# A change to a kernel

A Trainium2 kernel in Tile. Each change is traced through the code before it is run; then its result is given, and at the end why.

## The inputs

From the reference program:

~~~python
D_MODEL = 1024
BATCH = 1
SEQ = 512
DEPTH = 2
CHUNK = 64
N_MIXERS = 2
N_A_LAYERS = (DEPTH + 1) // 2
N_B_LAYERS = DEPTH // 2
PLE_DIM = 256
FFN_HIDDEN = 2816
ML_HEADS = 4
ML_DQK = D_MODEL // 4
ML_DV = D_MODEL // 2
ML_INNER = ML_HEADS * ML_DV
ML_QK = ML_HEADS * ML_DQK
ML_CONV = 4
ML_IN_COLS = 2 * ML_QK + 2 * ML_INNER + 2 * ML_HEADS
GM_BLOCK = 128
GM_GROUPS = 8
GM_WIDTH = 2 * D_MODEL
GM_GDIM = GM_WIDTH // GM_GROUPS
DN_ALPHA = (2.0 * DEPTH) ** 0.25
DN_BETA = (8.0 * DEPTH) ** -0.25
LN_EPS = 1e-5
kernel_name = 'hybrid_mlstm_gmlp_macaron_deepnorm'
_drawn_inputs = setup_inputs
def setup_inputs(seed: int = 0) -> dict:
    key = jax.random.key(seed)
    ks = jax.random.split(key, 32)
    nrm = lambda k, shape: jax.random.normal(k, shape, jnp.float32)
    D, F = D_MODEL, FFN_HIDDEN
    ml_b_in = 0.02 * nrm(ks[8], (N_A_LAYERS, ML_IN_COLS))
    ml_b_in = ml_b_in.at[:, -ML_HEADS:].add(jnp.linspace(3.0, 6.0, ML_HEADS, dtype=jnp.float32))
    return {
        'x': nrm(ks[0], (BATCH, SEQ, D)),
        'p': nrm(ks[1], (DEPTH, BATCH, SEQ, PLE_DIM)),
        'ln_g': 1.0 + 0.02 * nrm(ks[2], (DEPTH, 4, D)),
        'ln_b': 0.02 * nrm(ks[3], (DEPTH, 4, D)),
        'ffn1_wgu': nrm(ks[4], (DEPTH, D, 2 * F)) * D ** -0.5,
        'ffn1_wd': nrm(ks[5], (DEPTH, F, D)) * (F ** -0.5 * DN_BETA),
        'ffn2_wgu': nrm(ks[6], (DEPTH, D, 2 * F)) * D ** -0.5,
        'ffn2_wd': nrm(ks[7], (DEPTH, F, D)) * (F ** -0.5 * DN_BETA),
        'ml_w_in': nrm(ks[9], (N_A_LAYERS, D, ML_IN_COLS)) * D ** -0.5,
        'ml_b_in': ml_b_in,
        'ml_conv': nrm(ks[10], (N_A_LAYERS, ML_CONV, 2 * ML_QK)) * ML_CONV ** -0.5,
        'ml_norm_g': 1.0 + 0.02 * nrm(ks[11], (N_A_LAYERS, ML_INNER)),
        'ml_w_out': nrm(ks[12], (N_A_LAYERS, ML_INNER, D)) * (ML_INNER ** -0.5 * DN_BETA),
        'gm_w_in': nrm(ks[13], (N_B_LAYERS, D, 2 * GM_WIDTH)) * D ** -0.5,
        'gm_b_in': 0.02 * nrm(ks[14], (N_B_LAYERS, 2 * GM_WIDTH)),
        'gm_vn_g': 1.0 + 0.02 * nrm(ks[15], (N_B_LAYERS, GM_WIDTH)),
        'gm_vn_b': 0.02 * nrm(ks[16], (N_B_LAYERS, GM_WIDTH)),
        'gm_ws': nrm(ks[17], (N_B_LAYERS, GM_GROUPS, GM_BLOCK, GM_BLOCK)) * GM_BLOCK ** -0.5,
        'gm_bs': 1.0 + 0.02 * nrm(ks[18], (N_B_LAYERS, GM_GROUPS, GM_BLOCK)),
        'gm_w_out': nrm(ks[19], (N_B_LAYERS, GM_WIDTH, D)) * (GM_WIDTH ** -0.5 * DN_BETA),
        'ple_wp': nrm(ks[20], (DEPTH, PLE_DIM, D)) * (PLE_DIM ** -0.5 * DN_BETA),
        'ple_wg': nrm(ks[21], (DEPTH, D, D)) * D ** -0.5,
        'ple_bg': 0.02 * nrm(ks[22], (DEPTH, D)),
    }
def setup_inputs(seed=0):
    import zlib
    import numpy as np
    out = dict(_drawn_inputs(seed))
    spreads = {}
    factors = {'ml_norm_g': 23.067,
     'gm_b_in': 7.543,
     'gm_vn_g': 37.043,
     'gm_vn_b': 39.154,
     'gm_bs': 34.094,
     'ple_bg': 24.51}
    for name, (base, spread) in spreads.items():
        noise = np.random.default_rng([zlib.crc32(name.encode()), seed]).standard_normal(out[name].shape)
        drawn = base * np.exp(spread * noise) if base else spread * noise
        out[name] = __import__('jax').numpy.asarray(drawn.astype(out[name].dtype))
    for name, factor in factors.items():
        out[name] = (out[name] * factor).astype(out[name].dtype)
    return out
~~~

## The kernel

This version passes the check below. Parts that the changes do not touch are left out, as marked.

~~~python
from collections import deque
from contextlib import ExitStack
import concourse.bass as bass
import concourse.tile as tile
from concourse import mybir
from concourse.masks import make_identity
from concourse._compat import with_exitstack
F32 = mybir.dt.float32
F32R = mybir.dt.float32r
AF = mybir.ActivationFunctionType
OP = mybir.AluOpType
PSUM = bass.MemoryType.PSUM
DRAM = bass.MemoryType.DRAM
P = 128
D = 1024
KB = D // P
SEQ = 512
TB = SEQ // P
DEPTH = 2
HID = 2816
HB = HID // P
HEADS = 4
DQK = 256
DV = 512
QK = HEADS * DQK
INNER = HEADS * DV
HV = DV // 2
CONV = 4
GW = 2 * D
GRP = 8
PLE = 256
ALPHA = (2.0 * DEPTH) ** 0.25
EPS = 1e-5
NEG = -1e30
RAW_BUFS = 3
W_BUFS = 6
class Weights:
    def __init__(self, nc, raw_pool, split_pool):
        self.nc, self.raw_pool = nc, raw_pool
        self.pools = {"main": split_pool, "rows": None}
        self.loads, self.order = [], []
        self.left, self.raws = [], []
        self.next_split = 0
        self.ready = deque()
        self.free = {"main": W_BUFS, "rows": 0}
        self.held = []
    def add(self, *loads, kind="main"):
        first = len(self.loads)
        self.loads.extend(ap for ap, _ in loads)
        self.left.extend(len(views) for _, views in loads)
        for i in range(len(loads[0][1])):
            self.order.extend((first + j, views[i], kind) for j, (_, views) in enumerate(loads))
    def load(self):
        j = len(self.raws)
        if j >= len(self.loads) or (j >= RAW_BUFS and self.left[j - RAW_BUFS]):
            return False
        ap = self.loads[j]
        _, a, b = ap.shape
        raw = self.raw_pool.tile([P, 2048], F32, name="wraw", tag="wraw")
        raw = raw[:, :a * b].rearrange("p (a b) -> p a b", a=a)
        self.nc.sync.dma_start(raw, ap)
        self.raws.append(raw)
        return True
    def fill(self, most=1000):
        while most and self.next_split < len(self.order):
            j, view, kind = self.order[self.next_split]
            if not self.free[kind]:
                return
            while len(self.raws) <= j:
                self.load()
            raw = self.raws[j][view]
            shape = list(raw.shape)
            hi = self.pools[kind].tile(shape, F32R, name="whi", tag="whi")
            lo = self.pools[kind].tile(shape, F32R, name="wlo", tag="wlo")
            self.nc.scalar.activation(hi, raw, AF.Copy)
            self.nc.vector.tensor_sub(lo, raw, hi.bitcast(F32))
            self.ready.append((hi, lo))
            self.free[kind] -= 1
            self.next_split += 1
            self.left[j] -= 1
            most -= 1
            while self.load():
                pass
    def take(self):
        while not self.ready:
            self.refill()
        return self.ready.popleft()
    def release(self, n=1, kind="main", later=False):
        if later:
            self.held.extend([kind] * n)
        else:
            self.free[kind] += n
            self.fill()
    def refill(self, n=1):
        for kind in self.held[:n]:
            self.free[kind] += 1
        del self.held[:n]
        self.fill()
    def open_rows(self, pool, n):
        self.pools["rows"], self.free["rows"] = pool, n
@with_exitstack
def hybrid_trunk(ctx: ExitStack, tc, x, p, ln_g, ln_b, ffn1_wgu, ffn1_wd, ffn2_wgu, ffn2_wd,
                 ml_w_in, ml_b_in, ml_conv, ml_norm_g, ml_w_out,
                 gm_w_in, gm_b_in, gm_vn_g, gm_vn_b, gm_ws, gm_bs, gm_w_out,
                 ple_wp, ple_wg, ple_bg, out):
    nc = tc.nc
    ctx.enter_context(tc.manual_schedule())
    const = ctx.enter_context(tc.tile_pool(name="const", bufs=1))
    raw_pool = ctx.enter_context(tc.tile_pool(name="raw", bufs=RAW_BUFS))
    split_pool = ctx.enter_context(tc.tile_pool(name="split", bufs=W_BUFS))
    act = ctx.enter_context(tc.tile_pool(name="act", bufs=1))
    tmp = ctx.enter_context(tc.tile_pool(name="tmp", bufs=4))
    small = ctx.enter_context(tc.tile_pool(name="small", bufs=4))
    ps_up = ctx.enter_context(tc.tile_pool(name="ps_up", bufs=4, space=PSUM))
    ps_dn = ctx.enter_context(tc.tile_pool(name="ps_dn", bufs=4, space=PSUM))
    dram = ctx.enter_context(tc.tile_pool(name="dram", bufs=1, space=DRAM))
    mm = nc.tensor.matmul
    vec, sca, pool = nc.vector, nc.scalar, nc.gpsimd
    def mm3(ps, st, mv, start, stop):
        mm(ps, st[0], mv[0], start=start, stop=False)
        mm(ps, st[0], mv[1], start=False, stop=False)
        mm(ps, st[1], mv[0], start=False, stop=stop)
    def split(hi, lo, src):
        sca.activation(hi, src, AF.Copy)
        vec.tensor_sub(lo, src, hi.bitcast(F32))
    def up_bank(name):
        return ps_up.tile([P, 512], F32, name=name, tag="up")
    def dn_bank(name):
        return ps_dn.tile([P, 512], F32, name=name, tag="dn")
    def tmp_tile(name):
        return tmp.tile([P, 512], F32, name=name, tag="tmp")
    def row_ap(src, offset, n):
        return bass.AP(tensor=src.tensor, offset=src.offset + offset, ap=[[0, P], [1, n]])
    W = Weights(nc, raw_pool, split_pool)
    cols2 = [(slice(None), slice(None), slice(0, P)), (slice(None), slice(None), slice(P, 2 * P))]
    rows2 = [(slice(None), slice(0, 1)), (slice(None), slice(1, 2))]
    half4 = [(slice(None), slice(0, 2)), (slice(None), slice(2, 4))]
    def kp(w):
        return w.rearrange("(kb p) c -> p kb c", p=P)
    def w_cols(w, c0):
        return kp(w)[:, :, c0:c0 + 2 * P]
    def add_pairs(w, a0, b0):
        W.add((w_cols(w, a0), cols2), (w_cols(w, b0), cols2))
    def add_rows(w, kb, n, kind="main"):
        for k in range(kb, kb + n, 2):
            W.add((kp(w)[:, k:k + 2, :], rows2), kind=kind)
    def add_wide(w, c0):
        for k in (0, 4):
            W.add((kp(w)[:, k:k + 4, c0:c0 + 512], half4))
    FFN_CHUNKS = [2, 4, 4, 4, 4, 4]
    def ffn_weights(wgu, wd):
        at = 0
        for c, n in enumerate(FFN_CHUNKS):
            for b in range(n):
                if at in (0, HB - 1):
                    for c0 in (at * P, HID + at * P):
                        W.add((kp(wgu)[:, :, c0:c0 + P], [slice(None)]))
                elif at % 2:
                    add_pairs(wgu, at * P, HID + at * P)
                at += 1
                if b == 0 and c:
                    add_rows(wd, at - 1 - FFN_CHUNKS[c - 1], FFN_CHUNKS[c - 1], "rows")
        add_rows(wd, at - FFN_CHUNKS[-1], FFN_CHUNKS[-1], "rows")
    def ml_weights():
        win, wout = ml_w_in[0], ml_w_out[0]
        def o_w(h):
            add_rows(wout, 4 * h, 4)
        for h in range(HEADS):
            W.add((w_cols(win, h * DQK), cols2))
            W.add((w_cols(win, QK + h * DQK), cols2))
            add_wide(win, 2 * QK + h * DV)
            z0 = 2 * QK + INNER + h * DV
            W.add((w_cols(win, z0), cols2))
            W.add((w_cols(win, z0 + 2 * P), cols2))
            if h:
                o_w(h - 1)
        o_w(HEADS - 1)
    def gm_weights():
        win, wout = gm_w_in[0], gm_w_out[0]
        for c in range(4):
            add_wide(win, GW + c * 512)
        for b in range(16):
            if b in (0, 15):
                W.add((kp(win)[:, :, b * P:(b + 1) * P], [slice(None)]))
            elif b % 2:
                W.add((w_cols(win, b * P), cols2))
            if b and b % 4 == 0:
                add_rows(wout, b - 4, 4)
        add_rows(wout, 12, 4)
    def ple_weights(i):
        add_rows(ple_wp[i], 0, 2)
        add_wide(ple_wg[i], 0)
        add_wide(ple_wg[i], 512)
    ffn_weights(ffn1_wgu[0], ffn1_wd[0])
    ml_weights()
    ffn_weights(ffn2_wgu[0], ffn2_wd[0])
# ... lines 197 to 201 left out
    xt = act.tile([P, TB, D], F32, name="xt")
    xh = act.tile([P, KB, SEQ], F32R, name="xh")
    xl = act.tile([P, KB, SEQ], F32R, name="xl")
# ... lines 205 to 208 left out
    ident = const.tile([P, P], F32, name="ident")
    make_identity(nc, ident)
    eps_pow = const.tile([P, 1], F32, name="eps_pow")
    vec.memset(eps_pow, -0.5)
    def xs(kb, t0, t1):
        return xh[:, kb, t0:t1], xl[:, kb, t0:t1]
    def turn_x(t, bank=dn_bank):
        for g in range(2):
            ps = bank("xps").rearrange("p (k c) -> p k c", k=4)
            for k in range(4):
                kb = 4 * g + k
                nc.tensor.transpose(ps[:, k], xt[:, t, kb * P:(kb + 1) * P], ident)
            dst = (slice(None), slice(4 * g, 4 * g + 4), slice(t * P, (t + 1) * P))
            sca.activation(xh[dst], ps, AF.Copy)
            vec.tensor_sub(xl[dst], ps, xh[dst].bitcast(F32))
    NCOL = 160
    cols = const.tile([P, NCOL], F32, name="cols")
    col_at = {}
    def load_columns():
# ... lines 228 to 234 left out
        at, tiles = 0, []
        for name, ap in srcs:
# ... lines 237 to 239 left out
            while done < n:
                t, r = divmod(at, P)
                if t == len(tiles):
                    tiles.append(tmp.tile([P, P], F32, name=f"prow{t}", tag="pad", bufs=3))
# ... lines 244 to 247 left out
        assert at == NCOL
        def turn():
            ps = dn_bank("colps")
            for t, rows in enumerate(tiles):
                m = min(P, NCOL - t * P)
                nc.tensor.transpose(ps[:, t * P:t * P + m], rows[:m], ident[:m, :m])
            vec.tensor_copy(cols, ps[:, :NCOL])
        return turn
    gwh = const.tile([P, KB, 8], F32R, name="gwh")
    gwl = const.tile([P, KB, 8], F32R, name="gwl")
    gbias = const.tile([P, 8], F32, name="gbias")
    tri = const.tile([P, P], F32, name="tri")
    ones_r = const.tile([P, P], F32R, name="ones_r")
    all_ones = ones_r.bitcast(F32)
    def load_gates():
        o = 2 * QK + 2 * INNER
        graw = small.tile([P, KB, 8], F32, name="graw", bufs=1)
        sca.dma_start(graw, kp(ml_w_in[0])[:, :, o:])
        sca.dma_start(gbias, row_ap(ml_b_in, o, 8))
        def finish():
            vec.tensor_copy(gwh, graw)
            vec.tensor_sub(gwl, graw, gwh.bitcast(F32))
        vec.memset(all_ones, 1.0)
        pool.affine_select(out=tri, in_=all_ones, pattern=[[1, P]], compare_op=OP.is_ge, fill=0.0, base=0,
                           channel_multiplier=-1)
        return finish
    def col(name, i):
        c = col_at[name] + i
        return cols[:, c:c + 1]
    class Norm:
        def __init__(self, layer, k, out=None):
            self.out = out
            self.g_bc = act.tile([P, D], F32, name="g_bc", tag="g_bc")
            self.b_bc = act.tile([P, D], F32, name="b_bc", tag="b_bc")
            o = (layer * 4 + k) * D
            sca.dma_start(self.g_bc, row_ap(ln_g, o, D))
            sca.dma_start(self.b_bc, row_ap(ln_b, o, D))
        def moments(self, t):
            y = xt[:, t]
            st = small.tile([P, 2, 6], F32, name="st", tag="st")
            for h in range(2):
                vec.bn_stats(st[:, h], y[:, h * 512:(h + 1) * 512])
            mv = small.tile([P, 2], F32, name="mv", tag="mv")
            vec.bn_aggr(mv, st)
            rs = small.tile([P, 2], F32, name="rs", tag="rs")
            vec.tensor_scalar(rs[:, 0:1], mv[:, 1:2], EPS, None, op0=OP.add)
            pool.tensor_tensor(rs[:, 1:2], rs[:, 0:1], eps_pow, op=OP.pow)
            return y, mv[:, 0:1], rs[:, 1:2]
        def apply(self, t):
            y, mean, rstd = self.moments(t)
            for h in range(2):
                c = slice(h * 512, (h + 1) * 512)
                vec.scalar_tensor_tensor(y[:, c], y[:, c], mean, self.g_bc[:, c], op0=OP.subtract, op1=OP.mult)
                vec.scalar_tensor_tensor(y[:, c], y[:, c], rstd, self.b_bc[:, c], op0=OP.mult, op1=OP.add)
                if self.out is not None:
                    nc.sync.dma_start(self.out[0, t * P:(t + 1) * P, c], y[:, c])
    def residual(t, half, ps, first):
        dst = xt[:, t, half * 512:(half + 1) * 512]
        if first:
            vec.scalar_tensor_tensor(dst, dst, ALPHA, ps, op0=OP.mult, op1=OP.add)
        else:
            vec.tensor_add(dst, dst, ps)
    hooks = []
    def run_hook():
        if hooks:
            hooks.pop(0)()
    def set_hooks():
        hooks.extend([lambda: turn_x(TB - 2), lambda: turn_x(TB - 1)])
    def down(hs, first, norm=None, kind="main", later=False):
        n = len(hs)
        ws = []
        for t in range(TB):
            banks = [dn_bank("dps"), dn_bank("dps")]
            for k in range(n):
                if k == len(ws):
                    ws.append(W.take())
                if norm is not None and t >= 2 and k == 1:
                    turn_x(t - 2, up_bank)
                st = [a[:, t * P:(t + 1) * P] for a in hs[k]]
                for half, ps in enumerate(banks):
                    mv = [a[:, 0, half * 512:(half + 1) * 512] for a in ws[k]]
                    mm3(ps, st, mv, k == 0, k == n - 1)
            for half, ps in enumerate(banks):
                residual(t, half, ps, first)
            if norm is not None:
                norm.apply(t)
        W.release(n, kind, later)
        if norm is not None:
            set_hooks()
    def up(ps, w, t0=0, t1=SEQ):
        for kb in range(KB):
            mm3(ps[:, t0:t1], [a[:, kb] for a in w], xs(kb, t0, t1), kb == 0, kb == KB - 1)
    def up_staged(n):
        banks = [up_bank("sup") for _ in range(n)]
        ws = []
        for ps in banks:
            ws.append(W.take())
            up(ps, ws[-1], 0, 256)
            if len(ws) < n:
                run_hook()
        for ps, w in zip(banks, ws):
            up(ps, w, 256, SEQ)
        return banks
    def up_tokens(t, ws, ps, hook=None):
        for kb in range(KB):
            if kb // 2 == len(ws):
                ws.append(W.take())
            if kb == 2 and hook is not None:
                hook()
            mm3(ps, xs(kb, t * P, (t + 1) * P), [a[:, kb % 2] for a in ws[kb // 2]], kb == 0, kb == KB - 1)
    def new_h(pool):
        return (pool.tile([P, SEQ], F32R, name="hh", tag="hh"), pool.tile([P, SEQ], F32R, name="hl", tag="hl"))
    def ffn(layer, k, prepare=None):
        with tc.tile_pool(name="hpool", bufs=5) as hpool, tc.tile_pool(name="rows", bufs=4) as rows:
            W.open_rows(rows, 4)
            if prepare is not None:
                prepare(hpool)
            banks = deque(up_staged(3))
            staged = len(banks)
            def project():
                if banks:
                    return banks.popleft()
                ps = up_bank("fps")
                up(ps, W.take())
                return ps
            pending = None
            for c, n in enumerate(FFN_CHUNKS):
                hs = []
                for b in range(n):
                    sg, hf = tmp_tile("sg"), tmp_tile("hf")
                    pg = project()
                    sca.activation(sg, pg, AF.Silu)
                    W.release()
                    pu = project()
                    vec.scalar_tensor_tensor(hf, sg, 0.5, pu, op0=OP.mult, op1=OP.mult)
                    h = new_h(hpool)
                    split(h[0], h[1], hf)
                    hs.append(h)
                    W.release()
                    run_hook()
                    if b == 0 and pending is not None:
                        down(pending, c == 1, kind="rows")
                pending = hs
            down(pending, False, Norm(layer, k), kind="rows")
            W.open_rows(None, 0)
    def mlstm():
        b_in = ml_b_in
        with tc.tile_pool(name="ml", bufs=1) as mp:
            rows_d = dram.tile([HEADS, SEQ], F32, name="rows_d")
            reach = mp.tile([P, 4, TB, HEADS], F32, name="reach")
            floor = mp.tile([P, TB, HEADS], F32, name="floor")
            gt = mp.tile([P, 9, TB, HEADS], F32, name="gt")
            ig, lf, bc = (gt[:, i] for i in (0, 1, 2))
            gr = {}
            def flat(a):
                return a.rearrange("p a b -> p (a b)")
            def gate_products():
                ps = up_bank("gps")[:, :TB * 2 * HEADS].rearrange("p (t c) -> p t c", t=TB)
                for t in range(TB):
                    for kb in range(KB):
                        mm3(ps[:, t], xs(kb, t * P, (t + 1) * P), (gwh[:, kb], gwl[:, kb]), kb == 0, kb == KB - 1)
                fg, e, z, z2, q = (gt[:, i] for i in range(4, 9))
                vec.tensor_add(ig, ps[:, :, 0:4], gbias[:, None, 0:4].to_broadcast([P, TB, HEADS]))
                vec.tensor_add(fg, ps[:, :, 4:8], gbias[:, None, 4:8].to_broadcast([P, TB, HEADS]))
                vec.scalar_tensor_tensor(e, fg, -1.0, fg, op0=OP.mult, op1=OP.max)
                sca.activation(e, e, AF.Exp, scale=-1.0)
                vec.tensor_scalar(z, e, 2.0, None, op0=OP.add)
                vec.reciprocal(z, z)
                vec.tensor_mul(z, z, e)
                vec.tensor_mul(z2, z, z)
                n = 8
                vec.tensor_scalar(q, z2, 1.0 / (2 * n + 1), None, op0=OP.mult)
                for i in range(n - 1, 0, -1):
                    vec.scalar_tensor_tensor(q, q, 1.0 / (2 * i + 1), z2, op0=OP.add, op1=OP.mult)
                vec.scalar_tensor_tensor(q, q, 1.0, z, op0=OP.add, op1=OP.mult)
                vec.tensor_scalar(fg, fg, 0.0, None, op0=OP.min)
                vec.scalar_tensor_tensor(lf, q, -2.0, fg, op0=OP.mult, op1=OP.add)
            def gate_sums():
# ... lines 426 to 436 left out
                m = tmp.tile([HEADS, SEQ], F32, name="mrow", tag="pad", bufs=3)
                irow = tmp.tile([HEADS, SEQ], F32, name="irow_s", tag="pad", bufs=3)
# ... lines 439 to 445 left out
            def gate_rows():
                brow, mcol = up_bank("brow"), dn_bank("mcol")
                m = gr["m"]
                for j in range(TB):
                    nc.tensor.transpose(brow[:HEADS, j * P:(j + 1) * P], bc[:, j], ident)
                for j in range(TB):
                    nc.tensor.transpose(mcol[:, j * HEADS:(j + 1) * HEADS], m[:, j * P:(j + 1) * P],
                                        ident[:HEADS, :HEADS])
                r = tmp.tile([HEADS, SEQ], F32, name="rrow", tag="pad", bufs=3)
                vec.tensor_sub(r, brow[:HEADS], m)
                nc.gpsimd.dma_start(rows_d, r)
                sca.activation(flat(floor), mcol[:, :TB * HEADS], AF.Exp, scale=-1.0)
            def big(tag, dt, name):
                return mp.tile([P, 4, SEQ], dt, name=name, tag=tag)
            def project_qk(h, between=()):
                qh, ql = big("A", F32R, "qh"), big("B", F32R, "ql")
                banks = deque(up_staged(3) if hooks else ())
                for i in range(4):
                    if banks:
                        ps = banks.popleft()
                    else:
                        ps = up_bank("qps")
                        up(ps, W.take())
                    ch = (i // 2 * QK + h * DQK) // P + i % 2
                    pad = tmp.tile([P, SEQ + 4], F32, name="pad", tag="pad", bufs=3)
                    vec.memset(pad[:, 0:3], 0.0)
                    sca.activation(pad[:, 3:3 + SEQ], ps, AF.Identity, bias=col("b_qk", ch))
                    acc = tmp_tile("acc")
                    vec.tensor_scalar(acc, pad[:, 0:SEQ], col("conv", ch), None, op0=OP.mult)
                    for j in range(1, CONV):
                        vec.scalar_tensor_tensor(acc, pad[:, j:j + SEQ], col("conv", j * 16 + ch), acc,
                                                 op0=OP.mult, op1=OP.add)
                    sca.activation(acc, acc, AF.Silu)
                    split(qh[:, i], ql[:, i], acc)
                    W.release()
                    run_hook()
                    if i % 2 and i // 2 < len(between):
                        between[i // 2]()
                return qh, ql
            def project_v(h, between=()):
                ws = []
                vb = tmp.tile([P, DV], F32, name="vb", tag="tmp")
                sca.dma_start(vb, row_ap(b_in, 2 * QK + h * DV, DV))
                vh = mp.tile([P, TB, DV + 2], F32R, name="vh", tag="vh")
                vl = mp.tile([P, TB, DV], F32R, name="vl", tag="vl")
                vec.memset(vh[:, :, HV:HV + 2].bitcast(F32), 1.0)
                for t in range(TB):
                    ps = dn_bank("vps")
                    up_tokens(t, ws, ps)
                    vf = tmp_tile("vf")
                    vec.tensor_add(vf, ps, vb)
                    split(vh[:, t, :HV], vl[:, t, :HV], vf[:, :HV])
                    split(vh[:, t, HV + 2:], vl[:, t, HV:], vf[:, HV:])
                    if t < len(between):
                        between[t]()
                W.release(4, later=True)
                return vh, vl
            def project_z(h, sz, i):
                ps = up_bank("zps")
                up(ps, W.take())
                sca.activation(sz[:, i], ps, AF.Sigmoid, bias=col("b_z", h * 4 + i))
                vec.tensor_scalar(sz[:, i], sz[:, i], col("norm_g", h * 4 + i), None, op0=OP.mult)
                W.release()
            def load_row(h):
                rt = mp.tile([P, SEQ], F32, name="rbc", tag="rbc")
                nc.gpsimd.dma_start(rt, bass.AP(tensor=rows_d.tensor, offset=rows_d.offset + h * SEQ,
                                                ap=[[0, P], [1, SEQ]]))
                return rt
            def scores(h, qk, rt):
                qh, ql = qk
                res = []
                for j in range(TB):
# ... lines 518 to 523 left out
                    ex = tmp.tile([P, n], F32, name="ex", tag="pad", bufs=3)
# ... lines 525 to 531 left out
                    sh = mp.tile([P, n], F32R, name="sh", tag=f"sh{j}")
                    sl = mp.tile([P, n], F32R, name="sl", tag=f"sl{j}")
# ... lines 534 to 536 left out
            def mix(h, ss, v):
                vh, vl = v
                hn = big("A", F32, "hn")
                for t in reversed(range(TB)):
                    bank = up_bank if t >= 2 else dn_bank
                    pa, pb = bank("nps"), bank("nps")
                    for j in range(t + 1):
                        s = slice((t - j) * P, (t - j + 1) * P)
                        sh, sl = ss[j]
                        first, last = j == 0, j == t
                        mm(pa[:, :HV + 2], sh[:, s], vh[:, j, :HV + 2], start=first, stop=False)
                        mm(pa[:, :HV], sh[:, s], vl[:, j, :HV], start=False, stop=False)
                        mm(pa[:, :HV + 2], sl[:, s], vh[:, j, :HV + 2], start=False, stop=last)
                        mm(pb[:, :HV], sh[:, s], vh[:, j, HV + 2:], start=first, stop=False)
                        mm(pb[:, :HV], sh[:, s], vl[:, j, HV:], start=False, stop=False)
                        mm(pb[:, :HV], sl[:, s], vh[:, j, HV + 2:], start=False, stop=last)
                    r = small.tile([P, 6], F32, name="hr", tag="hr")
                    den = pa[:, HV:HV + 1]
                    st = small.tile([P, 2, 6], F32, name="hst", tag="st")
                    vec.bn_stats(st[:, 0], pa[:, :HV])
                    vec.tensor_scalar(r[:, 0:1], den, -1.0, floor[:, t, h:h + 1], op0=OP.mult, op1=OP.max)
                    vec.tensor_max(r[:, 0:1], r[:, 0:1], den)
                    vec.bn_stats(st[:, 1], pb[:, :HV])
                    vec.reciprocal(r[:, 1:2], r[:, 0:1])
                    vec.tensor_mul(r[:, 2:3], r[:, 1:2], r[:, 1:2])
                    mv = small.tile([P, 2], F32, name="hmv", tag="mv")
                    vec.bn_aggr(mv, st)
                    vec.tensor_scalar(r[:, 3:4], mv[:, 1:2], r[:, 2:3], EPS, op0=OP.mult, op1=OP.add)
                    pool.tensor_tensor(r[:, 4:5], r[:, 3:4], eps_pow, op=OP.pow)
                    vec.tensor_mul(r[:, 5:6], r[:, 4:5], r[:, 1:2])
                    for e, ps in enumerate((pa, pb)):
                        vec.tensor_scalar(hn[:, t, e * HV:(e + 1) * HV], ps[:, :HV], mv[:, 0:1], r[:, 5:6],
                                          op0=OP.subtract, op1=OP.mult)
                return hn
            def gate_turn(h, hn, sz):
                hh, hl = big("hh", F32R, "hh"), big("hl", F32R, "hl")
                for t in range(TB):
                    ps = up_bank("hps").rearrange("p (k c) -> p k c", k=4)
                    for i in range(4):
                        nc.tensor.transpose(ps[:, i], hn[:, t, i * P:(i + 1) * P], ident)
                    s = slice(t * P, (t + 1) * P)
                    hf = tmp_tile("hzf").rearrange("p (k c) -> p k c", k=4)
                    vec.tensor_mul(hf, ps, sz[:, :, s])
                    split(hh[:, :, s], hl[:, :, s], hf)
                return [(hh[:, i], hl[:, i]) for i in range(4)]
            prev = None
            for h in range(HEADS):
                if h == 0:
                    qk = project_qk(h, (gate_products,))
                    v = project_v(h, (gate_sums, gate_rows))
                    rt = load_row(h)
                else:
                    rt = load_row(h)
                    qk = project_qk(h)
                    v = project_v(h)
                ss = scores(h, qk, rt)
                sz = big("B", F32, "sz")
                for i in range(2):
                    project_z(h, sz, i)
                hn = mix(h, ss, v)
                W.refill(4)
                for i in range(2, 4):
                    project_z(h, sz, i)
                if prev is not None:
                    down(prev, h == 1, later=True)
                prev = gate_turn(h, hn, sz)
                W.refill(4)
            down(prev, False, Norm(0, 1))
    def gmlp():
        with tc.tile_pool(name="gm", bufs=1) as mp, tc.tile_pool(name="ghpool", bufs=4) as hpool:
            vf = mp.tile([P, TB, GW], F32, name="gvf")
            wsh = mp.tile([P, GRP, P], F32R, name="wsh")
            wsl = mp.tile([P, GRP, P], F32R, name="wsl")
            wsts = [hpool.tile([P, 4, P], F32, name="wst", tag="hh") for _ in range(2)]
            for a in range(2):
                sca.dma_start(wsts[a], gm_ws[0, 4 * a:4 * a + 4].rearrange("g t s -> t g s"))
            def spatial_weights():
                rsum = act.tile([P, GRP, P], F32, name="rsum", tag="g_bc")
                bsb = act.tile([P, GRP, P], F32, name="bsb", tag="b_bc")
                sca.dma_start(bsb.rearrange("p g c -> p (g c)"), row_ap(gm_bs, 0, GRP * P))
                for a in range(2):
                    wst = wsts[a]
                    ps = up_bank("wsps").rearrange("p (k c) -> p k c", k=4)
                    for k in range(4):
                        nc.tensor.transpose(ps[:, k], wst[:, k], ident)
                    s = slice(4 * a, 4 * a + 4)
                    sca.activation(wsh[:, s], ps, AF.Copy)
                    vec.tensor_sub(wsl[:, s], ps, wsh[:, s].bitcast(F32))
                vec.memset(wsh[64:128, :, 0:64].bitcast(F32), 0.0)
                vec.memset(wsl[64:128, :, 0:64].bitcast(F32), 0.0)
                for a in range(2):
                    s = slice(4 * a, 4 * a + 4)
                    ps = up_bank("rsps")
                    mm(ps, ones_r, wsh[:, s].rearrange("p g c -> p (g c)"), start=True, stop=False)
                    mm(ps, ones_r, wsl[:, s].rearrange("p g c -> p (g c)"), start=False, stop=True)
                    vec.tensor_copy(rsum[:, s].rearrange("p g c -> p (g c)"), ps)
                return rsum, bsb
            st = mp.tile([P, TB, 4, 6], F32, name="gst")
            for c in range(4):
                ws = []
                vb = tmp.tile([P, 512], F32, name="gvb", tag="tmp")
                sca.dma_start(vb, row_ap(gm_b_in, GW + c * 512, 512))
                for t in range(TB):
                    if t:
                        run_hook()
                    ps = dn_bank("gvps")
                    up_tokens(t, ws, ps)
                    dst = vf[:, t, c * 512:(c + 1) * 512]
                    vec.tensor_add(dst, ps, vb)
                    sca.activation(dst, dst, AF.Gelu)
                    vec.bn_stats(st[:, t, c], dst)
                    if c == 3:
                        mv = small.tile([P, 2], F32, name="gmv", tag="mv")
                        vec.bn_aggr(mv, st[:, t])
                        rs = small.tile([P, 2], F32, name="grs", tag="rs")
                        vec.tensor_scalar(rs[:, 0:1], mv[:, 1:2], EPS, None, op0=OP.add)
                        pool.tensor_tensor(rs[:, 1:2], rs[:, 0:1], eps_pow, op=OP.pow)
                        vec.tensor_scalar(vf[:, t], vf[:, t], mv[:, 0:1], rs[:, 1:2], op0=OP.subtract, op1=OP.mult)
                W.release(4)
                if c == 1:
                    rsum, bsb = spatial_weights()
            def gate_u(b):
                ps = up_bank("gups")
                up(ps, W.take())
                uf = tmp.tile([P, SEQ], F32, name="guf", tag="pad", bufs=3)
                sca.activation(uf, ps, AF.Gelu, bias=col("b_u", b))
                return uf
            def split_v(b):
                if b % 2:
                    vh, vl = (tmp.tile([P, TB, P], F32R, name="gv", tag="tmp") for _ in range(2))
                else:
                    vh = mp.tile([P, TB, P], F32R, name="gvh", tag="gvh")
                    vl = mp.tile([P, TB, P], F32R, name="gvl", tag="gvl")
                split(vh, vl, vf[:, :, b * P:(b + 1) * P])
                return vh, vl
            def spatial(b, uf, v):
# ... lines 673 to 677 left out
                add = mp.tile([P, P], F32, name="gadd", tag="gadd", bufs=2)
# ... lines 679 to 706 left out
    def ffn_ple(i, last):
        with tc.tile_pool(name="ple", bufs=1) as ple_pool:
            ph = ple_pool.tile([P, 2, SEQ], F32R, name="ph")
            pl = ple_pool.tile([P, 2, SEQ], F32R, name="pl")
            def turn_p(hpool):
                pts = [hpool.tile([P, 2, PLE], F32, name="pt", tag="hh") for _ in range(2)]
                for e, pt in enumerate(pts):
                    sca.dma_start(pt, p[i, 0, e * 256:(e + 1) * 256].rearrange("(t p) c -> p t c", p=P))
                def turn():
                    for k in range(2):
                        ps = dn_bank("ptp")
                        for t in range(TB):
                            nc.tensor.transpose(ps[:, t * P:(t + 1) * P], pts[t // 2][:, t % 2, k * P:(k + 1) * P],
                                                ident)
                        sca.activation(ph[:, k], ps, AF.Copy)
                        vec.tensor_sub(pl[:, k], ps, ph[:, k].bitcast(F32))
                hooks.append(turn)
            ffn(i, 2, turn_p)
            with tc.tile_pool(name="ple2", bufs=1) as mp:
                bg = mp.tile([P, D], F32, name="bgb")
                sca.dma_start(bg, row_ap(ple_bg, i * D, D))
                pw = mp.tile([P, TB, D], F32, name="pw")
                ws = [W.take(), W.take()]
                for t in range(TB):
                    for half in range(2):
                        ps = up_bank("pwp")
                        for k in range(2):
                            s = slice(t * P, (t + 1) * P)
                            mm3(ps, (ph[:, k, s], pl[:, k, s]), [a[:, 0, half * 512:(half + 1) * 512] for a in ws[k]],
                                k == 0, k == 1)
                        sca.activation(pw[:, t, half * 512:(half + 1) * 512], ps, AF.Copy)
                    run_hook()
                W.release(2)
                for half in range(2):
                    if half:
                        norm = Norm(i, 3, out if last else None)
                    c = slice(half * 512, (half + 1) * 512)
                    ws = []
                    for t in range(TB):
                        ps = dn_bank("gps")
                        turn = half and not last and t >= 2
                        up_tokens(t, ws, ps, (lambda: turn_x(t - 2, up_bank)) if turn else None)
                        g = tmp_tile("pg")
                        vec.tensor_add(g, ps, bg[:, c])
                        sca.activation(g, g, AF.Sigmoid)
                        vec.tensor_mul(g, g, pw[:, t, c])
                        vec.scalar_tensor_tensor(xt[:, t, c], xt[:, t, c], ALPHA, g, op0=OP.mult, op1=OP.add)
                        if half:
                            norm.apply(t)
                    W.release(4)
                if not last:
                    set_hooks()
    turn_x(0)
    turn_x(1)
    W.fill(3)
    hooks.extend([lambda: turn_x(2), lambda: turn_x(3), W.fill, load_columns(), load_gates()])
    ffn(0, 0)
    mlstm()
    ffn_ple(0, False)
    ffn(1, 0)
    gmlp()
    ffn_ple(1, True)
_INS = ['x', 'p', 'ln_g', 'ln_b', 'ffn1_wgu', 'ffn1_wd', 'ffn2_wgu', 'ffn2_wd',
        'ml_w_in', 'ml_b_in', 'ml_conv', 'ml_norm_g', 'ml_w_out',
        'gm_w_in', 'gm_b_in', 'gm_vn_g', 'gm_vn_b', 'gm_ws', 'gm_bs', 'gm_w_out',
        'ple_wp', 'ple_wg', 'ple_bg']
def kernel(**inputs):
# ... lines 774 to 780 left out
    for name in _INS:
        a = _np.ascontiguousarray(inputs[name])
        arrays[f"in_{name}_dram"] = a
        args.append(nc.dram_tensor(f"in_{name}_dram", a.shape, _mybir.dt.from_np(a.dtype), kind="ExternalInput").ap())
    args.append(nc.dram_tensor("out_0_dram", (1, SEQ, D), F32, kind="ExternalOutput").ap())
# ... lines 786 to 790 left out
~~~

## The check

Each version is built for the chip and then run in the instruction-level simulator with its race detector on. The run must end, and the outputs must be finite and agree with the reference within bounds. A version can fail by a data race, a semaphore race, a deadlock, NaN or inf, wrong values, a read of memory that it has not written, or a refusal by the build. The simulator fills memory that was never written with NaN and refuses most reads of bytes that still belong to an earlier tile. Tile gives a tile its slot at its first write; tiles of one tag take their slots in the order in which the code first writes them, while other ready work may be reordered; a deadlock over slots is found when the kernel is built.

## Change 1, to the kernel above

~~~diff
--- before.py
+++ after.py
@@ -61,7 +61,7 @@
         self.nc.sync.dma_start(raw, ap)
         self.raws.append(raw)
         return True
-    def fill(self, most=1000):
+    def fill(self, most=1000, low=None):
         while most and self.next_split < len(self.order):
             j, view, kind = self.order[self.next_split]
             if not self.free[kind]:
@@ -73,7 +73,7 @@
             hi = self.pools[kind].tile(shape, F32R, name="whi", tag="whi")
             lo = self.pools[kind].tile(shape, F32R, name="wlo", tag="wlo")
             self.nc.scalar.activation(hi, raw, AF.Copy)
-            self.nc.vector.tensor_sub(lo, raw, hi.bitcast(F32))
+            (low or self.nc.vector).tensor_sub(lo, raw, hi.bitcast(F32))
             self.ready.append((hi, lo))
             self.free[kind] -= 1
             self.next_split += 1
@@ -85,12 +85,12 @@
         while not self.ready:
             self.refill()
         return self.ready.popleft()
-    def release(self, n=1, kind="main", later=False):
+    def release(self, n=1, kind="main", later=False, low=None):
         if later:
             self.held.extend([kind] * n)
         else:
             self.free[kind] += n
-            self.fill()
+            self.fill(low=low)
     def refill(self, n=1):
         for kind in self.held[:n]:
             self.free[kind] += 1
@@ -144,9 +144,9 @@
     def add_rows(w, kb, n, kind="main"):
         for k in range(kb, kb + n, 2):
             W.add((kp(w)[:, k:k + 2, :], rows2), kind=kind)
-    def add_wide(w, c0):
+    def add_wide(w, c0, kind="main"):
         for k in (0, 4):
-            W.add((kp(w)[:, k:k + 4, c0:c0 + 512], half4))
+            W.add((kp(w)[:, k:k + 4, c0:c0 + 512], half4), kind=kind)
     FFN_CHUNKS = [2, 4, 4, 4, 4, 4]
     def ffn_weights(wgu, wd):
         at = 0
@@ -190,7 +190,7 @@
     def ple_weights(i):
         add_rows(ple_wp[i], 0, 2)
         add_wide(ple_wg[i], 0)
-        add_wide(ple_wg[i], 512)
+        add_wide(ple_wg[i], 512, "rows")
     ffn_weights(ffn1_wgu[0], ffn1_wd[0])
     ml_weights()
     ffn_weights(ffn2_wgu[0], ffn2_wd[0])
@@ -255,7 +255,7 @@
         return turn
     gwh = const.tile([P, KB, 8], F32R, name="gwh")
     gwl = const.tile([P, KB, 8], F32R, name="gwl")
-    gbias = const.tile([P, 8], F32, name="gbias")
+    gbias = const.tile([2 * HEADS, 1], F32, name="gbias")
     tri = const.tile([P, P], F32, name="tri")
     ones_r = const.tile([P, P], F32R, name="ones_r")
     all_ones = ones_r.bitcast(F32)
@@ -263,7 +263,7 @@
         o = 2 * QK + 2 * INNER
         graw = small.tile([P, KB, 8], F32, name="graw", bufs=1)
         sca.dma_start(graw, kp(ml_w_in[0])[:, :, o:])
-        sca.dma_start(gbias, row_ap(ml_b_in, o, 8))
+        sca.dma_start(gbias, ml_b_in[0, o:].rearrange("(a c) -> a c", c=1))
         def finish():
             vec.tensor_copy(gwh, graw)
             vec.tensor_sub(gwl, graw, gwh.bitcast(F32))
@@ -282,19 +282,18 @@
             o = (layer * 4 + k) * D
             sca.dma_start(self.g_bc, row_ap(ln_g, o, D))
             sca.dma_start(self.b_bc, row_ap(ln_b, o, D))
-        def moments(self, t):
+        def stats(self, t, i, n):
+            if i == 0:
+                self.st = small.tile([P, n, 6], F32, name="st", tag=f"st{n}")
+            vec.bn_stats(self.st[:, i], xt[:, t, i * D // n:(i + 1) * D // n])
+        def apply(self, t):
             y = xt[:, t]
-            st = small.tile([P, 2, 6], F32, name="st", tag="st")
-            for h in range(2):
-                vec.bn_stats(st[:, h], y[:, h * 512:(h + 1) * 512])
             mv = small.tile([P, 2], F32, name="mv", tag="mv")
-            vec.bn_aggr(mv, st)
+            vec.bn_aggr(mv, self.st)
             rs = small.tile([P, 2], F32, name="rs", tag="rs")
             vec.tensor_scalar(rs[:, 0:1], mv[:, 1:2], EPS, None, op0=OP.add)
             pool.tensor_tensor(rs[:, 1:2], rs[:, 0:1], eps_pow, op=OP.pow)
-            return y, mv[:, 0:1], rs[:, 1:2]
-        def apply(self, t):
-            y, mean, rstd = self.moments(t)
+            mean, rstd = mv[:, 0:1], rs[:, 1:2]
             for h in range(2):
                 c = slice(h * 512, (h + 1) * 512)
                 vec.scalar_tensor_tensor(y[:, c], y[:, c], mean, self.g_bc[:, c], op0=OP.subtract, op1=OP.mult)
@@ -312,8 +311,8 @@
         if hooks:
             hooks.pop(0)()
     def set_hooks():
-        hooks.extend([lambda: turn_x(TB - 2), lambda: turn_x(TB - 1)])
-    def down(hs, first, norm=None, kind="main", later=False):
+        hooks.extend([lambda: turn_x(TB - 2), lambda: turn_x(TB - 1), lambda: W.refill(3)])
+    def down(hs, first, norm=None, kind="main"):
         n = len(hs)
         ws = []
         for t in range(TB):
@@ -327,11 +326,17 @@
                 for half, ps in enumerate(banks):
                     mv = [a[:, 0, half * 512:(half + 1) * 512] for a in ws[k]]
                     mm3(ps, st, mv, k == 0, k == n - 1)
+                if t == TB - 1:
+                    if norm is None:
+                        W.release(1, kind)
+                    elif kind == "main":
+                        W.release(later=k > 0, low=pool)
             for half, ps in enumerate(banks):
                 residual(t, half, ps, first)
+                if norm is not None:
+                    norm.stats(t, half, 2)
             if norm is not None:
                 norm.apply(t)
-        W.release(n, kind, later)
         if norm is not None:
             set_hooks()
     def up(ps, w, t0=0, t1=SEQ):
@@ -348,13 +353,15 @@
         for ps, w in zip(banks, ws):
             up(ps, w, 256, SEQ)
         return banks
-    def up_tokens(t, ws, ps, hook=None):
+    def up_tokens(t, ws, ps, c=slice(0, 512), hook=None, kind="main", release=True):
         for kb in range(KB):
             if kb // 2 == len(ws):
                 ws.append(W.take())
             if kb == 2 and hook is not None:
                 hook()
-            mm3(ps, xs(kb, t * P, (t + 1) * P), [a[:, kb % 2] for a in ws[kb // 2]], kb == 0, kb == KB - 1)
+            mm3(ps, xs(kb, t * P, (t + 1) * P), [a[:, kb % 2, c] for a in ws[kb // 2]], kb == 0, kb == KB - 1)
+            if t == TB - 1 and kb % 2 and release:
+                W.release(1, kind)
     def new_h(pool):
         return (pool.tile([P, SEQ], F32R, name="hh", tag="hh"), pool.tile([P, SEQ], F32R, name="hl", tag="hl"))
     def ffn(layer, k, prepare=None):
@@ -402,13 +409,19 @@
             def flat(a):
                 return a.rearrange("p a b -> p (a b)")
             def gate_products():
-                ps = up_bank("gps")[:, :TB * 2 * HEADS].rearrange("p (t c) -> p t c", t=TB)
+                ps = up_bank("gps")
+                for kb in range(KB):
+                    mm3(ps[:2 * HEADS], (gwh[:, kb], gwl[:, kb]), xs(kb, 0, SEQ), kb == 0, kb == KB - 1)
+                g = tmp.tile([2 * HEADS, SEQ], F32, name="grow", tag="pad", bufs=3)
+                sca.activation(g, ps[:2 * HEADS], AF.Identity, bias=gbias)
+                gr["g"] = g
+            def gate_logs():
+                ps = up_bank("gcol")[:, :TB * 2 * HEADS].rearrange("p (t c) -> p t c", t=TB)
                 for t in range(TB):
-                    for kb in range(KB):
-                        mm3(ps[:, t], xs(kb, t * P, (t + 1) * P), (gwh[:, kb], gwl[:, kb]), kb == 0, kb == KB - 1)
+                    nc.tensor.transpose(ps[:, t], gr["g"][:, t * P:(t + 1) * P], ident[:2 * HEADS, :2 * HEADS])
                 fg, e, z, z2, q = (gt[:, i] for i in range(4, 9))
-                vec.tensor_add(ig, ps[:, :, 0:4], gbias[:, None, 0:4].to_broadcast([P, TB, HEADS]))
-                vec.tensor_add(fg, ps[:, :, 4:8], gbias[:, None, 4:8].to_broadcast([P, TB, HEADS]))
+                vec.tensor_copy(ig, ps[:, :, 0:HEADS])
+                vec.tensor_copy(fg, ps[:, :, HEADS:])
                 vec.scalar_tensor_tensor(e, fg, -1.0, fg, op0=OP.mult, op1=OP.max)
                 sca.activation(e, e, AF.Exp, scale=-1.0)
                 vec.tensor_scalar(z, e, 2.0, None, op0=OP.add)
@@ -496,9 +509,8 @@
                     vec.tensor_add(vf, ps, vb)
                     split(vh[:, t, :HV], vl[:, t, :HV], vf[:, :HV])
                     split(vh[:, t, HV + 2:], vl[:, t, HV:], vf[:, HV:])
-                    if t < len(between):
+                    if t < len(between) and between[t]:
                         between[t]()
-                W.release(4, later=True)
                 return vh, vl
             def project_z(h, sz, i):
                 ps = up_bank("zps")
@@ -582,8 +594,8 @@
             prev = None
             for h in range(HEADS):
                 if h == 0:
-                    qk = project_qk(h, (gate_products,))
-                    v = project_v(h, (gate_sums, gate_rows))
+                    qk = project_qk(h, (gate_products, gate_logs))
+                    v = project_v(h, (None, gate_sums, gate_rows))
                     rt = load_row(h)
                 else:
                     rt = load_row(h)
@@ -594,13 +606,11 @@
                 for i in range(2):
                     project_z(h, sz, i)
                 hn = mix(h, ss, v)
-                W.refill(4)
                 for i in range(2, 4):
                     project_z(h, sz, i)
                 if prev is not None:
-                    down(prev, h == 1, later=True)
+                    down(prev, h == 1)
                 prev = gate_turn(h, hn, sz)
-                W.refill(4)
             down(prev, False, Norm(0, 1))
     def gmlp():
         with tc.tile_pool(name="gm", bufs=1) as mp, tc.tile_pool(name="ghpool", bufs=4) as hpool:
@@ -624,13 +634,14 @@
                     vec.tensor_sub(wsl[:, s], ps, wsh[:, s].bitcast(F32))
                 vec.memset(wsh[64:128, :, 0:64].bitcast(F32), 0.0)
                 vec.memset(wsl[64:128, :, 0:64].bitcast(F32), 0.0)
+                return rsum, bsb
+            def spatial_sums(rsum):
                 for a in range(2):
                     s = slice(4 * a, 4 * a + 4)
                     ps = up_bank("rsps")
                     mm(ps, ones_r, wsh[:, s].rearrange("p g c -> p (g c)"), start=True, stop=False)
                     mm(ps, ones_r, wsl[:, s].rearrange("p g c -> p (g c)"), start=False, stop=True)
                     vec.tensor_copy(rsum[:, s].rearrange("p g c -> p (g c)"), ps)
-                return rsum, bsb
             st = mp.tile([P, TB, 4, 6], F32, name="gst")
             for c in range(4):
                 ws = []
@@ -652,9 +663,10 @@
                         vec.tensor_scalar(rs[:, 0:1], mv[:, 1:2], EPS, None, op0=OP.add)
                         pool.tensor_tensor(rs[:, 1:2], rs[:, 0:1], eps_pow, op=OP.pow)
                         vec.tensor_scalar(vf[:, t], vf[:, t], mv[:, 0:1], rs[:, 1:2], op0=OP.subtract, op1=OP.mult)
-                W.release(4)
                 if c == 1:
                     rsum, bsb = spatial_weights()
+                if c == 2:
+                    spatial_sums(rsum)
             def gate_u(b):
                 ps = up_bank("gups")
                 up(ps, W.take())
@@ -722,7 +734,8 @@
                         vec.tensor_sub(pl[:, k], ps, ph[:, k].bitcast(F32))
                 hooks.append(turn)
             ffn(i, 2, turn_p)
-            with tc.tile_pool(name="ple2", bufs=1) as mp:
+            with tc.tile_pool(name="ple2", bufs=1) as mp, tc.tile_pool(name="rows", bufs=4) as rows:
+                W.open_rows(rows, 4)
                 bg = mp.tile([P, D], F32, name="bgb")
                 sca.dma_start(bg, row_ap(ple_bg, i * D, D))
                 pw = mp.tile([P, TB, D], F32, name="pw")
@@ -737,25 +750,29 @@
                         sca.activation(pw[:, t, half * 512:(half + 1) * 512], ps, AF.Copy)
                     run_hook()
                 W.release(2)
-                for half in range(2):
-                    if half:
-                        norm = Norm(i, 3, out if last else None)
-                    c = slice(half * 512, (half + 1) * 512)
-                    ws = []
-                    for t in range(TB):
-                        ps = dn_bank("gps")
-                        turn = half and not last and t >= 2
-                        up_tokens(t, ws, ps, (lambda: turn_x(t - 2, up_bank)) if turn else None)
-                        g = tmp_tile("pg")
+                while hooks:
+                    run_hook()
+                norm = Norm(i, 3, out if last else None)
+                ws = [[], []]
+                for t in range(TB):
+                    n = 4 if last and t == TB - 1 else 2
+                    m = D // n
+                    for e in range(n):
+                        half, c = e * m // 512, slice(e * m, (e + 1) * m)
+                        ps = dn_bank("gps")[:, :m]
+                        turn = (lambda: turn_x(t - 1, up_bank)) if half and t and not last else None
+                        up_tokens(t, ws[half], ps, slice(e * m % 512, e * m % 512 + m), turn,
+                                  ("main", "rows")[half], (e + 1) * m % 512 == 0)
+                        g = tmp_tile("pg")[:, :m]
                         vec.tensor_add(g, ps, bg[:, c])
                         sca.activation(g, g, AF.Sigmoid)
                         vec.tensor_mul(g, g, pw[:, t, c])
                         vec.scalar_tensor_tensor(xt[:, t, c], xt[:, t, c], ALPHA, g, op0=OP.mult, op1=OP.add)
-                        if half:
-                            norm.apply(t)
-                    W.release(4)
+                        norm.stats(t, e, n)
+                    norm.apply(t)
+                W.open_rows(None, 0)
                 if not last:
-                    set_hooks()
+                    hooks.append(lambda: turn_x(TB - 1))
     turn_x(0)
     turn_x(1)
     W.fill(3)
~~~

### Trace

1. Hunks in order.
   - `fill`/`release`: new `low` engine for the residual subtraction.
   - `add_wide`: `kind`; the second half of `ple_wg` (four views) becomes kind "rows".
   - `gbias`: [8, 1] instead of [P, 8], with a new DMA.
   - `Norm`: `stats` replaces `moments`; tags `st2`, `st4`.
   - `set_hooks`: third hook `W.refill(3)`.
   - `down`: releases inside k at t = 3; `later` is gone.
   - `up_tokens`: column slice, and releases at t = 3.
   - Gates: computed transposed, with `grow` in tag "pad"; new `gate_logs`.
   - `project_v`, mlstm loop, gmlp: block releases and refills removed; `spatial_sums` split off.
   - `ffn_ple`: a "rows" pool beside `ple2`; token loop outside, column loop inside.

2. `low=pool`: the operands are `raw`, `hi.bitcast(F32)` and `lo`, all in SBUF. Of the memory spaces, GpSimd is barred only from PSUM, so the operands' places are legal. The Trainium skill does not say whether an F32R output there is special. The read of `hi` is a normal dependency on the ACT copy.

3. Gates. o = 2048 + 4096 = 6144 and the row has 6152 columns, so `ml_b_in[0, o:]` gives 8 values as [8, 1]. `mm3(ps[:2 * HEADS], (gwh[:, kb], gwl[:, kb]), xs(kb, 0, SEQ), ...)` has stationary [128, 8], moving [128, 512] and output [8, 512], which is one bank. The three products are the same set as before. `gate_logs` turns [8, 128] into `ps[:, t]` [128, 8]; columns 0:4 are ig and 4:8 are fg, as before. Are all tokens turned? `up_staged(3)` runs two hooks, `turn_x(2)` and `turn_x(3)`, before `gate_products`. Closed.

4. Can `grow` block tag "pad" (3 slots)? The first writes are pad0, pad1, grow, pad2, pad3, and then `gate_logs` reads grow. pad2 and pad3 reuse the slots of pad0 and pad1, whose convolutions are already emitted. No wait is circular. The inside of `gate_sums` is left out.

5. Norm. In `down` each `residual(t, half, ...)` precedes `norm.stats(t, half, 2)`. In the last layer at t = 3, four quarters of 256 columns have equal counts, and `st4` is written at i = 0..3 before `bn_aggr`. Closed.

6. PLE data. At t, half 1, `turn_x(t - 1)` overwrites token block t-1 of `xh`. Both halves of t-1 were emitted earlier, and `norm.apply(t - 1)` is done. Blocks 0..2 are turned in the loop, and block 3 by the hook in the next `up_staged`, ahead of its 256..512 half. The `run_hook` calls in the `pw` loop run the old turns first. With n = 4, release is true for e = 1 and e = 3 only, when each weight's second column slice has been read. Closed.

7. Hook order in `ffn(0, 2)`: turn_x 2, turn_x 3, refill, turn. The `pt` tiles hold 2 of 5 "hh" slots; two h tiles follow before `turn` runs at b = 1. At most 4 are live. Closed. The refill finds the three held `o_w` slots; `up_staged` needs 3 ready weights, and 2 plus the one released at k = 0 give 3.

8. gmlp: `rsum` is first written in `spatial_sums` at c = 2; its `g_bc` predecessor is finished. The calls in the left-out part are not judged.

9. Space. PLE peak: 8 (ph, pl) + 20 (bg, pw) + 32 (rows) = 60 KiB; ffn under `ple_pool` is 8 + 20 + 32 = 60 KiB already. For gmlp, in bytes:
   - const 2724, raw 24576, split 49152, act 57344, tmp 14384, small 608 + 576 new: 149364.
   - gm 32768 + 8192 + 384 + 4096 + 1024 + 16384 = 62848.
   - Sum 212212, plus about 430 of padding, against about 208 KiB.

   mlstm is 149364 + 62368 = 211732. The visible tiles fit narrowly; left-out lines could hold more.

10. Row counts in ffn. 22 row weights, pool of 4, 18 released by the five downs without norm: free is 4 - 22 + 18 = 0 at the end. So `ple_wg` rows cannot enter the ffn's pool. Closed by the omitted release under `norm`, kind "rows".

11. Row counts in PLE for i = 0. Main holds wp (2) and the first wide half (4). `W.open_rows(rows, 4)` precedes every later fill, so the four wide "rows" views land in the new pool. `W.release(2)` then lets in the next two main weights. The queue is FIFO and `ffn(1, 0)` consumes next, so these must be its block 0 gate and up (lines 197 to 201 are left out, but the take order forces this). At t = 3, half 0 releases four main slots one by one, filled by the pair of blocks 1 and 2: g1, u1, g2, u2.

12. What does half 1 at t = 3 then do? `W.release(1, kind)` with "rows" makes free["rows"] 1 at kb = 1 and calls `fill`. The next entry, by `ffn_weights`, after 2 + 4 main views is `add_rows(wd, 0, 2, "rows")`: at = 3, chunk 1, b = 0. So `self.pools[kind].tile(...)` takes a slot of PLE's `rows` pool for row weight 0 of the next ffn; kb = 3 does the same for row weight 1. At kb = 5 and 7 the next entry is a main one with free 0, so filling stops. This is certain for i = 0.

13. `W.open_rows(None, 0)` drops only the pool name and count; the two pairs stay in `ready`. The `with` then closes the pool. `ffn(1, 0)` opens `hpool` and its own `rows` over the freed space. The first `down(pending, c == 1, kind="rows")` pops tiles of a closed pool. A tile's release depends on all its accessors, and these accessors include matmuls that need `h` from the newly opened `hpool`. If the new pools wait for the closed region to be released, `h` waits on those matmuls and they wait on `h`: a cycle over slots.

14. Could it be harmless? With stacked placement the old pool lies at 28..60 KiB and the new `rows` at 20..52 KiB, with `hpool` at 0..20. Chunk 1's row weights come 8 main views later, with six main slots, so they are emitted after the first `down`. By addresses alone the stale tiles might survive. The count is also wrong (4 + 2 for 4 slots), though the order keeps at most four live. How the builder treats a tile used after its pool closes is not shown, so a pass or a refused read stays possible.

15. Weighing: the gates, norms, hooks and PSUM uses close. The one certain fault is the pair of row weights allocated from PLE's `rows` pool and read after it closes. The likeliest first symptom is a wait cycle over freed pool space found at build; next likeliest is a refused read. The narrow space sum ranks below.

Verdict before the run: it deadlocks (chance of passing: 32 in 100).

### Result

The version deadlocked.

~~~text
DeadlockException: Deadlock detected!
Tile whi_10988 (needed by I-10990, InstActivation from kernel.py::75) is waiting for a slot of tag 'whi' (without tag= or offset=, a tile's tag is its name) of pool 'rows' (bufs=4); all of that tag's slots are held by whi_10762, whi_10766, whi_10772, whi_10776.
Tile wraw_10996 (needed by I-10997, InstDMACopy from kernel.py::61) is waiting for a slot of tag 'wraw' (without tag= or offset=, a tile's tag is its name) of pool 'raw' (bufs=3); all of that tag's slots are held by wraw_10916, wraw_10950, wraw_10986.
Tile dps_11054 (needed by I-11056, InstMatmult from kernel.py::120) is waiting for a slot of tag 'dn' of pool 'ps_dn' (bufs=4); all of that tag's slots are held by dps_10998, dps_10999, dps_11026, dps_11027.
If the tiles on a line above must be live at the same time, raise bufs= for their tag or give some of them another tag.
  line 803, in kernel: with _tile.TileContext(nc) as tc:
~~~

## Trying a fix

Pool `rows` cannot give `whi_10988` a slot; `whi_10762`, `whi_10766`, `whi_10772` and `whi_10776` hold all four. In `ffn_ple(0, ...)`, half 1's "rows" releases at t = 3 let `fill` take row weights 0 and 1 of `ffn(1, 0)` early (steps 11 and 12). `open_rows(rows, 4)` then grants four more, and their release in the first `down` leaves the count two too high. Only six main views separate rows 14..17 from rows 18..21. So block 18's last release fills u21, then rows 18 (`whi_10988`) and 19, just before `dps_10998` starts the four-weight `down` that reads the held rows. Step 14 missed this tail; the `raw` and `dn` waits follow. The slip is the true `release` argument for half 1; a repair can skip it, as `down` does with a norm for kind "rows". Moving `open_rows` up would leave the fill asking for a missing pool.

~~~diff
--- before.py
+++ after.py
@@ -763,5 +763,5 @@
                         turn = (lambda: turn_x(t - 1, up_bank)) if half and t and not last else None
                         up_tokens(t, ws[half], ps, slice(e * m % 512, e * m % 512 + m), turn,
-                                  ("main", "rows")[half], (e + 1) * m % 512 == 0)
+                                  ("main", "rows")[half], (e + 1) * m % 512 == 0 and not half)
                         g = tmp_tile("pg")[:, :m]
                         vec.tensor_add(g, ps, bg[:, c])
~~~

With no release for half 1, the row count stays 0 until `ffn(1, 0)` opens its own pool, so all 22 of its row weights use those four slots and the count ends at 0. Six main weights are ready there, and `up_staged(3)` needs three. Half 0 still releases its slots. Remaining risks are a fault in the later, partly left-out gmlp code that the deadlock hid, the narrow space sum, or a race; none is visible in the printed lines. Chance of passing: 84 in 100.

The patched version passed the check.

The pass confirms that the count in `rows` was the fault, and the patched version was not run on a chip. The patch cures it: `rows` now gets back only slots it lent. Given up is the early split of row weights 0 and 1 during the PLE loop; the "rows" argument for half 1 no longer has any effect. That `ffn(1, 0)` follows in the queue rests on left-out lines, which the try leaves unsaid.

## Why change 1 failed

The rule comes from `Weights`: `free[kind]` must count the free slots of the pool now behind that kind, so a release may give back only a slot that this pool lent. Before the change the second half of `ple_wg` was of kind "main", so `free["rows"]` stayed 0 in the part of `ffn_ple` after its `ffn` call, and no row weight crossed from one pool to the next. Each FFN then opened 4, lent 22 and got all 22 back, because `down` released its rows with a norm too.

On a chip. The build stops while the instructions are being ordered, so no program exists and nothing reaches a chip.

The trace in hindsight. The forecast of a deadlock was right, by a wrong cause. Step 12 found the origin, though the take order it used rests partly on left-out lines.

Step 13 is false: "`h` waits on those matmuls and they wait on `h`". The message lists `rows`, `raw` and `ps_dn`, and no `hpool` tile.

Step 14 is false: "the order keeps at most four live". It reached the count 4 + 2 but did not run it to the last chunk, where six row weights are asked for at once. Step 10's `4 - 22 + 18 = 0` holds for the other FFNs but not for `ffn(1, 0)`, whose own pool would lend only 20 of the 22; its conclusion about the `ple_wg` rows stands.

Step 15 ranks "a wait cycle over freed pool space" as the first symptom, which repeats step 13.

The read of row weights 0 and 1 after PLE's pool closes is absent from the patched version. Whether it alone would fail was not run. The pass settles the space doubt of step 9, whose `const 2724` still counts `gbias` at its old 32 bytes; the new [8, 1] tile holds 4 before padding, so its sums before padding are 28 bytes too high.

To carry over. When a prefetcher counts slots by kind and the pool behind a kind is swapped, check that every item returned to the new count was taken from it, and run the count through the last chunk, where fewer other items stand between two groups.
